# A change to a kernel

A Trainium2 kernel in raw Bass. Each change is traced through the code before it is run; then its result is given, and at the end why.

## The inputs

From the reference program:

~~~python
D_MODEL = 1024
BATCH = 1
SEQ = 1024
DEPTH = 1
N_HEADS = 8
HEAD_DIM = 64
ATTN_WIDTH = N_HEADS * HEAD_DIM
IDX_HEADS = 8
IDX_DIM = 64
INDEX_TOPK_MAX = 256
CONV_WIDTH = 512
CONV_GROUPS = 8
CONV_K = 3
N_BRANCHES = 2
D_FF = 2816
FFN_CONV_K = 3
Q_BLOCK = 64
EPS = 1e-6
kernel_name = "hybrid_gated_dsa_shortconv_convffn"
SPLIT_SIZES = (
    ATTN_WIDTH,
    ATTN_WIDTH,
    ATTN_WIDTH,
    IDX_HEADS * IDX_DIM,
    IDX_DIM,
    IDX_HEADS,
    CONV_WIDTH,
    CONV_WIDTH,
    CONV_WIDTH,
    N_BRANCHES * D_MODEL,
)
IN_COLS = sum(SPLIT_SIZES)
_drawn_inputs = setup_inputs
def setup_inputs(seed: int = 0) -> dict:
    key = jax.random.key(seed)
    ks = jax.random.split(key, 16)
    f32 = jnp.float32
    def nrm(k, shape, scale):
        return jax.random.normal(k, shape, f32) * scale
    return {
        "x": jax.random.normal(ks[0], (BATCH, SEQ, D_MODEL), f32),
        "norm_mix_g": 1.0 + nrm(ks[1], (DEPTH, D_MODEL), 0.02),
        "w_in": nrm(ks[2], (DEPTH, D_MODEL, IN_COLS), D_MODEL ** -0.5),
        "b_gate": nrm(ks[3], (DEPTH, N_BRANCHES * D_MODEL), 0.02),
        "w_attn_out": nrm(ks[4], (DEPTH, ATTN_WIDTH, D_MODEL), ATTN_WIDTH ** -0.5),
        "conv_w": nrm(ks[5], (DEPTH, CONV_K, CONV_WIDTH), CONV_K ** -0.5),
        "w_conv_out": nrm(ks[6], (DEPTH, CONV_WIDTH, D_MODEL), CONV_WIDTH ** -0.5),
        "w_o": nrm(ks[7], (DEPTH, D_MODEL, D_MODEL), D_MODEL ** -0.5),
        "norm_ffn_g": 1.0 + nrm(ks[8], (DEPTH, D_MODEL), 0.02),
        "w_up": nrm(ks[9], (DEPTH, D_MODEL, 2 * D_FF), D_MODEL ** -0.5),
        "ffn_conv_w": nrm(ks[10], (DEPTH, FFN_CONV_K, 2 * D_FF), FFN_CONV_K ** -0.5),
        "w_down": nrm(ks[11], (DEPTH, D_FF, D_MODEL), D_FF ** -0.5),
        "norm_final_g": 1.0 + nrm(ks[12], (D_MODEL,), 0.02),
    }
def setup_inputs(seed=0):
    import zlib
    import numpy as np
    out = dict(_drawn_inputs(seed))
    spreads = {}
    factors = {'b_gate': 8.0, 'norm_ffn_g': 4.434, 'norm_final_g': 2.894}
    for name, (base, spread) in spreads.items():
        noise = np.random.default_rng([zlib.crc32(name.encode()), seed]).standard_normal(out[name].shape)
        drawn = base * np.exp(spread * noise) if base else spread * noise
        out[name] = __import__('jax').numpy.asarray(drawn.astype(out[name].dtype))
    for name, factor in factors.items():
        out[name] = (out[name] * factor).astype(out[name].dtype)
    return out
~~~

## The kernel

This version passes the check below. Parts that the changes do not touch are left out, as marked.

~~~python
from contextlib import ExitStack, contextmanager
import numpy as np
import concourse.bass as bass
from concourse import mybir
P = 128
D = 1024
S = 1024
DT = D // P
ST = S // P
NH = 8
HD = 64
PT_ = NH * HD // P
CW = 512
CT = CW // P
FF = 2816
FT = FF // P
TOPK = 256
EPS = 1e-6
HALF = 512
Q0, K0, V0 = 0, 512, 1024
IQ0, IK0, IW0 = 1536, 2048, 2112
CH0, CB0, CC0, G0 = 2120, 2632, 3144, 3656
PAIRS = ST * PT_
C_IKW = 0
C_IQ = 1
C_CONV = 5
C_GROUP = 17
C_Q = 29
C_K = 33
C_V = 37
C_GA = 41
C_AO = 49
C_WO = 53
C_FF = 61
N_CHUNKS = 127
T_GMIX, T_GFFN, T_GFIN, T_BIAS = 0, 8, 16, 24
T_CONV = 40
T_FCONV = T_CONV + 3 * CT
N_CONST = T_FCONV + 3 * 2 * FT
TAKEN = -3e38
ACAUSAL = -1e38
UNCHOSEN = -2e38
MASKED = -1e30
def mask_at(t):
    return P * t * (t + 1) // 2
def wide(w):
    return w // PT_ >= 4
def s_names(w):
    return [("s", w, 0), ("s", w, 1)] if wide(w) else [("s", w)]
def pt_names(w):
    return [("pt", w, 0), ("pt", w, 1)] if wide(w) else [("pt", w, 0)]
def tickets():
    order = ["n0_sum", "n0_bc", "ikw", *[("iq", p) for p in range(PT_)], "iw_tok"]
    order += [("dots", t, h) for t in range(2, ST) for h in range(NH)]
    order += [("conv", n) for n in range(3 * CT)]
    for j in range(4):
        order += [("gc", 2 * j), ("gc", 2 * j + 1), ("co", 2 * j), ("co", 2 * j + 1)]
    order += [("q", p) for p in range(PT_)] + [("k", p) for p in range(PT_)]
    order += [("v", 0)]
    for p in range(1, PT_):
        order += [("v", p), ("vt", p - 1)]
    order += [("ga", 0), ("vt", PT_ - 1)] + [("ga", e) for e in range(1, DT)]
    order += s_names(0) + s_names(1)
    for w in range(PAIRS + 1):
        if w < PAIRS:
            order += pt_names(w)
        if w + 2 < PAIRS:
            order += s_names(w + 2)
        if w >= 1:
            order += [("o", w - 1)]
    order += [("ao", e) for e in range(DT)] + [("wo", e) for e in range(DT)]
    order += ["n1_sum", "n1_bc"]
    order += [("up", 0, m) for m in range(4)]
    for g in range(1, FT // 2):
        order += [("up", g, m) for m in range(4)] + [("dn", g - 1, e) for e in range(DT)]
    order += [("dn", FT // 2 - 1, e) for e in range(DT)]
    order += ["n2_sum", "n2_bc"]
    return {name: n for n, name in enumerate(order)}
def build(nc, xT, wts, consts, outT, bc_dram, ga_dram):
    f32, f32r = mybir.dt.float32, mybir.dt.float32r
    ALU, ACT = mybir.AluOpType, mybir.ActivationFunctionType
    ds = bass.ds
    U = tickets()
    scale = float(HD) ** -0.5
    iw_scale = float(NH) ** -0.5 * float(HD) ** -0.5
    KB = 1024
    base = 16512
    X = base
    Q = X + 64 * KB
    M = Q + 80 * KB
    W = M + 18 * KB
    G = W + 28 * KB
    Z = G + 8 * KB
    def at(name, shape, dt, where):
        return nc.alloc_sbuf_tensor_at(name, [P, *shape], dt, offset=where)
# ... lines 96 to 100 left out
    ident = at("ident", [P], f32, Z + 1024)
    ones = at("ones", [P], f32, Z + 1536)
    small = at("small", [64], f32, Z + 2048)
    iw_tok = at("iw_tok", [ST, NH], f32, Z + 2304)
    att_small = at("att_small", [4, 4], f32, Z + 2560)
    top8 = at("top8", [8], f32, Z + 2624)
    xn_hi = at("xn_hi", [DT, S], f32r, X)
    xn_lo = at("xn_lo", [DT, S], f32r, X + 32 * KB)
    x_in = at("x_in", [DT, S], f32, Q)
# ... lines 110 to 122 left out
    q_raw = at("q_raw", [PT_, S], f32, Q)
    k_hi = at("k_hi", [PT_, S], f32r, Q + 16 * KB)
    k_lo = at("k_lo", [PT_, S], f32r, Q + 32 * KB)
    v_hi = at("v_hi", [ST, NH * HD], f32r, Q + 48 * KB)
    v_lo = at("v_lo", [ST, NH * HD], f32r, Q + 64 * KB)
    mask = at("mask", [ST * (ST + 1) // 2 * P], f32, M)
    probs = at("probs", [2, 2, S], f32, X)
    qs_hi = at("qs_hi", [2, PT_, P], f32r, X + 16 * KB)
    qs_lo = at("qs_lo", [2, PT_, P], f32r, X + 20 * KB)
    pt_hi = at("pt_hi", [2, ST, 2 * P], f32r, X + 32 * KB)
    pt_lo = at("pt_lo", [2, ST, 2 * P], f32r, X + 48 * KB)
    at_hi = at("at_hi", [PT_, S], f32r, X + 32 * KB)
    at_lo = at("at_lo", [PT_, S], f32r, X + 48 * KB)
    gate_in = at("gate_in", [2, 2, S], f32, M)
# ... lines 137 to 145 left out
    with ctx:
        pair = [ctx.enter_context(nc.psum_tensor(f"pair{i}", [P, S], f32)) for i in range(4)]
        def sem(name):
            return ctx.enter_context(nc.semaphore(name))
# ... lines 150 to 153 left out
        out_ready = sem("out_ready")
# ... lines 155 to 167 left out
        ga_stored = [sem("ga_stored0"), sem("ga_stored1")]
        k_staged, k_lo_done, v_staged, v_lo_done = sem("k_staged"), sem("k_lo_done"), sem("v_staged"), sem("v_lo_done")
        qs_hi_done, qs_lo_done = sem("qs_hi_done"), sem("qs_lo_done")
        exp_done, recip_done, probs_done = sem("exp_done"), sem("recip_done"), sem("probs_done")
        pt_hi_done, at_hi_done, at_lo_done = sem("pt_hi_done"), sem("at_hi_done"), sem("at_lo_done")
        gate_loaded = [sem("gate_loaded0"), sem("gate_loaded1")]
        merged, mg_hi_done, mg_lo_done = sem("merged"), sem("mg_hi_done"), sem("mg_lo_done")
# ... lines 175 to 178 left out
        block = ctx.enter_context(nc.Block())
        def wait_output(eng, name, more=0):
            eng.wait_ge(out_ready, U[name] + 1 + more)
        def wait_evacuated(eng, name, laps=0):
            eng.wait_ge(evacuated[U[name] % 4], U[name] // 4 + 1 + laps)
        def psum(name):
            return pair[U[name] % 4]
        def freed(name):
            return evacuated[U[name] % 4]
        def logits_of(w, a):
            n = (w // PT_ + 1) * P
            return (("s", w, a), slice(0, n)) if wide(w) else (("s", w), slice(a * HALF, a * HALF + n))
        last_of = [("ikw")] + [("iq", p) for p in range(PT_)] + [("conv", n) for n in range(12)]
        for j in range(4):
            last_of += [("gc", 2 * j), ("gc", 2 * j + 1), ("co", 2 * j + 1)]
        last_of += [("q", p) for p in range(4)] + [("k", p) for p in range(4)] + [("v", p) for p in range(4)]
# ... lines 195 to 201 left out
        def _(sp):
            def load_chunk(c, lap=None):
                if c >= 3:
                    sp.wait_ge(w_lo_done, c - 2 + (0 if lap is None else 12 * lap))
                src = wts[c] if lap is None else wts[ds(c + 12 * lap, 1)].rearrange("a p n -> p (a n)")
                sp.dma_start(w_raw[:, c % 3].rearrange("p a b -> p (a b)"), src).then_inc(w_loaded[c % 3], 16)
# ... lines 208 to 210 left out
            for c in range(C_AO + 5):
# ... lines 212 to 218 left out
                if 0 <= e < DT:
                    wait_evacuated(sp, ("ga", e))
                    sp.dma_start(ga_dram[e], stage[:, e % 2]).then_inc(ga_stored[e % 2], 16)
            wait_evacuated(sp, s_names(PAIRS - 1)[-1])
            for n in range(2):
                sp.wait_ge(bc_stored[n], 16 * DT // 2)
                sp.wait_ge(ga_stored[n], 16 * DT // 2)
            for e in range(DT):
                if e >= 2:
                    sp.wait_ge(merged, e - 1)
                sp.dma_start(gate_in[:, e % 2, 0], ga_dram[e]).then_inc(gate_loaded[e % 2], 16)
                sp.dma_start(gate_in[:, e % 2, 1], bc_dram[e]).then_inc(gate_loaded[e % 2], 16)
                if e == 1:
                    wait_evacuated(sp, ("o", PAIRS - 1))
                    for d in range(DT):
                        sp.dma_start(h[:, d], xT[d]).then_inc(x_loaded[d], 16)
            for c in range(C_AO + 5, C_FF + 6):
                load_chunk(c)
# ... lines 237 to 239 left out
            for d in range(DT):
                sp.wait_ge(out_scaled, d + 1)
                sp.dma_start(outT[d], nrm_x[:, d % 2]).then_inc(out_stored[d % 2], 16)
            for n in range(2):
                sp.wait_ge(out_stored[n], 16 * DT // 2)
        @block.tensor
        def _(pe):
            def take_pair(name, more=0, laps=0):
                if U[name] >= 4:
                    pe.wait_ge(evacuated[U[name] % 4], U[name] // 4 + laps)
            def three(out, w_h, w_l, x_h, x_l, first, last):
                nc.tensor.matmul(out, w_h, x_h, start=first, stop=False)
                nc.tensor.matmul(out, w_h, x_l, start=False, stop=False)
                return nc.tensor.matmul(out, w_l, x_h, start=False, stop=last)
            def product(name, slot, blocks, x_h, x_l, each_k=None):
                for half in range(2):
                    cols = slice(half * HALF, (half + 1) * HALF)
                    for n, b in enumerate(blocks):
                        if each_k is not None and half == 0:
                            each_k(n)
                        last = three(psum(name)[:, cols], w_hi[:, slot, b], w_lo[:, slot, b],
                                     x_h(n)[:, cols], x_l(n)[:, cols], n == 0, n == len(blocks) - 1)
                last.then_inc(out_ready, 1)
            def chunk(c, names, x_h, x_l, each_k=None, lap=None, laps_psum=0):
                pe.wait_ge(w_lo_done, c + 1 + (0 if lap is None else 12 * lap))
                per = 8 // len(names)
                for n, name in enumerate(names):
                    take_pair(name, laps=laps_psum)
                    product(name, c % 2, range(n * per, (n + 1) * per), x_h, x_l, each_k)
# ... lines 269 to 285 left out
            def from_xn():
                return (lambda k: xn_hi[:, k]), (lambda k: xn_lo[:, k])
# ... lines 288 to 323 left out
            def v_transposes(p):
                take_pair(("vt", p))
                wait_evacuated(pe, ("v", p))
                for t in range(ST):
                    last = nc.tensor.transpose(psum(("vt", p))[:, t * P:(t + 1) * P],
                                               stage[:, 0, t * P:(t + 1) * P], ident[:])
                last.then_inc(out_ready, 1)
            for p in range(PT_):
                chunk(C_V + p, [("v", p)], *from_xn())
# ... lines 333 to 335 left out
            v_transposes(PT_ - 1)
            for e in range(1, DT):
                chunk(C_GA + e, [("ga", e)], *from_xn())
            def logits(w):
                t, p = divmod(w, PT_)
                pe.wait_ge(qs_lo_done, t + 1)
                for name in s_names(w):
                    take_pair(name)
                for a in range(2):
                    r = slice(HD * a, HD * a + HD)
                    name, c = logits_of(w, a)
                    for k0 in range(0, (t + 1) * P, HALF):
                        k1 = min(k0 + HALF, (t + 1) * P)
                        last = three(psum(name)[:, c.start + k0:c.start + k1],
                                     qs_hi[r, t % 2, p], qs_lo[r, t % 2, p],
                                     k_hi[r, p, k0:k1], k_lo[r, p, k0:k1], True, True)
                    if wide(w) or a == 1:
                        last.then_inc(out_ready, 1)
            def transpose_probs(w):
                for b, name in enumerate(pt_names(w)):
                    take_pair(name)
                    for a in range(2):
                        pe.wait_ge(probs_done, 2 * w + a + 1)
                        for kb in range(4 * b, min(4 * b + 4, w // PT_ + 1)):
                            col = (2 * (kb - 4 * b) + a) * P
                            last = nc.tensor.transpose(psum(name)[:, col:col + P],
                                                       probs[:, w % 2, a, kb * P:(kb + 1) * P], ident[:])
                    last.then_inc(out_ready, 1)
            def probs_times_v(w):
                t, p = divmod(w, PT_)
                take_pair(("o", w))
                for name in pt_names(w):
                    wait_evacuated(pe, name)
                for kb in range(t + 1):
                    last = three(psum(("o", w))[:, 0:2 * P], v_hi[:, kb, p * P:(p + 1) * P],
                                 v_lo[:, kb, p * P:(p + 1) * P], pt_hi[:, w % 2, kb], pt_lo[:, w % 2, kb],
                                 kb == 0, kb == t)
                last.then_inc(out_ready, 1)
            pe.wait_ge(k_lo_done, PT_)
            pe.wait_ge(v_lo_done, PT_)
            logits(0)
            logits(1)
            for w in range(PAIRS + 1):
                if w < PAIRS:
                    transpose_probs(w)
                if w + 2 < PAIRS:
                    logits(w + 2)
                if w >= 1:
                    probs_times_v(w - 1)
            for j in range(4):
                chunk(C_AO + j, [("ao", 2 * j), ("ao", 2 * j + 1)], lambda k: at_hi[:, k], lambda k: at_lo[:, k],
                      each_k=(lambda k: pe.wait_ge(at_lo_done, k + 1)) if j == 0 else None)
            for e in range(DT):
                chunk(C_WO + e, [("wo", e)], lambda k: mg_hi[:, k], lambda k: mg_lo[:, k],
                      each_k=(lambda k: pe.wait_ge(mg_lo_done, k + 1)) if e == 0 else None)
            norm(1)
            def up(g, c, more=None, laps=0):
                for m in range(4):
                    chunk(c + m, [("up", g, m)], lambda k: xm_hi[:, k], lambda k: xm_lo[:, k],
                          each_k=(lambda k: pe.wait_ge(norm_lo, DT + k + 1)) if g == 0 and m == 0 else None,
                          lap=more, laps_psum=laps)
            def down(g, c, more=None, laps=0):
                pe.wait_ge(u_lo_done, 2 * g + 2 + (0 if more is None else 4 * more))
                for n in range(2):
                    chunk(c + n, [("dn", g, 4 * n + e) for e in range(4)],
                          lambda k: u_hi[:, g % 2, k], lambda k: u_lo[:, g % 2, k], lap=more, laps_psum=laps)
# ... lines 402 to 409 left out
        def _(act):
            A = nc.scalar
            def split(c, lap=None):
                act.wait_ge(w_loaded[c % 3], 16 * (c // 3 + 1) + (0 if lap is None else 64 * lap))
                if c >= 2:
                    wait_output(act, last_of[c - 2], 0 if lap is None else 24 * lap)
                A.copy(w_hi[:, c % 2], w_raw[:, c % 3]).then_inc(w_hi_done, 1)
            def norm(n, src, arrived):
                for d in range(DT):
                    arrived(d)
                    if DT * n + d >= 2:
                        act.wait_ge(acc_done, DT * n + d - 1)
                    A.activation(stage[:, d % 2], src[:, d], ACT.Square).then_inc(square_done, 1)
                act.wait_ge(var_done, n + 1)
                A.activation(small[:, 8:16], small[:, 0:8], ACT.Sqrt).then_inc(sqrt_done, 1)
            def norm_split(n, hi):
                for d in range(DT):
                    act.wait_ge(scaled_done, DT * n + d + 1)
                    A.copy(hi[:, d], nrm_x[:, d % 2]).then_inc(norm_hi, 1)
            def after(c):
                split(c + 2)
# ... lines 431 to 455 left out
            def conv_hi(p):
                act.wait_ge(conv_step, 5 * (p + 1))
                A.copy(cv_hi[:, p], conv_b[:, p]).then_inc(conv_hi_done, 1)
# ... lines 459 to 502 left out
            def v_split(p):
                wait_output(act, ("vt", p))
                src = psum(("vt", p))[:].rearrange("p (t c) -> p t c", c=P)
                if p:
                    act.wait_ge(v_lo_done, p)
                A.copy(stage[:, 1], psum(("vt", p))[:]).then_inc(v_staged, 1)
                A.copy(v_hi[:, :, p * P:(p + 1) * P], src).then_inc(freed(("vt", p)), 1)
# ... lines 510 to 519 left out
            for e in range(DT):
# ... lines 521 to 528 left out
                A.activation(stage[:, e % 2], psum(("ga", e))[:], ACT.Sigmoid,
                             bias=const[:, T_BIAS + e:T_BIAS + e + 1]).then_inc(freed(("ga", e)), 1)
                after(C_GA + e)
            def q_split(t):
                if t == 0:
                    wait_output(act, ("ga", DT - 1))
                else:
                    wait_output(act, s_names(PT_ * (t - 1))[-1])
                A.copy(qs_hi[:, t % 2], q_raw[:, :, t * P:(t + 1) * P]).then_inc(qs_hi_done, 1)
            def exponentials(w, a):
                n = (w // PT_ + 1) * P
                x = probs[:, w % 2, a, 0:n]
                wait_evacuated(act, logits_of(w, a)[0])
                k = 2 * (w % 2) + a
                A.activation(x, x, ACT.Exp, scale=-1.0, bias=att_small[:, 0, k:k + 1],
                             accum_out=att_small[:, 1, k:k + 1]).then_inc(exp_done, 1)
            def probs_hi(w, b):
                n = 2 * P * (min(4 * b + 4, w // PT_ + 1) - 4 * b)
                name = ("pt", w, b)
                wait_output(act, name)
                if w >= 2:
                    wait_output(act, ("o", w - 2))
                A.copy(pt_hi[:, w % 2, 4 * b:4 * b + n // (2 * P)], psum(name)[:, 0:n]).then_inc(pt_hi_done, 1)
            def outputs(w):
                t, p = divmod(w, PT_)
                name = ("o", w)
                wait_output(act, name)
                cols = slice(t * P, (t + 1) * P)
                A.copy(q_raw[0:HD, p, cols], psum(name)[0:HD, 0:P])
                A.copy(q_raw[HD:P, p, cols], psum(name)[HD:P, P:2 * P]).then_inc(freed(name), 1)
            q_split(0)
            exponentials(0, 0)
            exponentials(0, 1)
            for w in range(PAIRS + 2):
                if w >= 2:
                    outputs(w - 2)
                if w < PAIRS:
                    probs_hi(w, 0)
                if w + 1 < PAIRS:
                    exponentials(w + 1, 0)
                if w < PAIRS and wide(w):
                    probs_hi(w, 1)
                if w + 1 < PAIRS:
                    exponentials(w + 1, 1)
                if w % PT_ == 1 and w // PT_ + 1 < ST:
                    q_split(w // PT_ + 1)
            wait_evacuated(act, ("o", PAIRS - 1))
            for p in range(PT_):
                A.copy(at_hi[:, p], q_raw[:, p]).then_inc(at_hi_done, 1)
            for e in range(DT):
                act.wait_ge(merged, e + 1)
                A.copy(mg_hi[:, e], stage[:, e % 2]).then_inc(mg_hi_done, 1)
                if e % 2:
                    after(C_AO + e // 2)
            def h_ready(e):
                wait_evacuated(act, ("wo", e))
                if e == 0:
                    act.wait_ge(mg_lo_done, DT)
# ... lines 587 to 596 left out
            def tap2(g, m, col, more=0, laps=0, wait_slot=True):
                wait_output(act, ("up", g, m), more)
                A.activation(ff_t[:, m], psum(("up", g, m))[:], ACT.Copy, scale=const[:, col]).then_inc(tap2_done, 1)
# ... lines 600 to 619 left out
            def ffn_hi(g, a, groups, j):
                act.wait_ge(ff_done, 2 * groups + a + 1)
                A.copy(u_hi[:, g % 2, a], ff_t[:, 2 * a + 1]).then_inc(u_hi_done, 1)
# ... lines 623 to 640 left out
        def _(pool):
            G_ = nc.gpsimd
            def lo(c, lap=None):
                pool.wait_ge(w_hi_done, c + 1 + (0 if lap is None else 12 * lap))
                G_.tensor_tensor(w_lo[:, c % 2], w_raw[:, c % 3], w_hi[:, c % 2].bitcast(f32),
                                 ALU.subtract).then_inc(w_lo_done, 1)
# ... lines 647 to 690 left out
            def v_lo_part(p):
                pool.wait_ge(v_staged, p + 1)
                wait_evacuated(pool, ("vt", p))
                G_.tensor_tensor(v_lo[:, :, p * P:(p + 1) * P],
                                 stage[:, 1].rearrange("p (t c) -> p t c", c=P),
                                 v_hi[:, :, p * P:(p + 1) * P].bitcast(f32), ALU.subtract).then_inc(v_lo_done, 1)
            for p in range(PT_):
                lo(C_V + p + 2)
# ... lines 699 to 701 left out
            v_lo_part(PT_ - 1)
            for c in range(C_GA + 3, C_AO + 2):
                lo(c)
            for v in range(2 * PAIRS):
                w, a = divmod(v, 2)
                x = probs[:, w % 2, a, 0:(w // PT_ + 1) * P]
                k = 2 * (w % 2) + a
                pool.wait_ge(recip_done, v + 1)
                G_.tensor_scalar(x, x, att_small[:, 2, k:k + 1], None, ALU.mult).then_inc(probs_done, 1)
            for c in range(C_AO + 2, C_FF + 6):
                lo(c)
            def u_lo_part(g, a, n):
                pool.wait_ge(u_hi_done, n)
                G_.tensor_tensor(u_lo[:, g % 2, a], ff_t[:, 2 * a + 1], u_hi[:, g % 2, a].bitcast(f32),
                                 ALU.subtract).then_inc(u_lo_done, 1)
            u_lo_part(0, 0, 1)
            u_lo_part(0, 1, 2)
# ... lines 719 to 728 left out
        def _(dve):
            V = nc.vector
            steps = {}
            def step(s, ins):
                steps[s.name] = steps.get(s.name, 0) + 1
                ins.then_inc(s, 1)
                dve.wait_ge(s, steps[s.name])
            def accumulate(n, d):
                dve.wait_ge(square_done, DT * n + d + 1)
                if DT * n + d:
                    dve.wait_ge(acc_done, DT * n + d)
                if d == 0:
                    if n:
                        wait_output(dve, f"n{n - 1}_sum")
                    V.tensor_copy(nrm_acc[:], stage[:, 0]).then_inc(acc_done, 1)
                else:
                    V.tensor_tensor(nrm_acc[:], nrm_acc[:], stage[:, d % 2], ALU.add).then_inc(acc_done, 1)
# ... lines 746 to 770 left out
                def low(d):
                    dve.wait_ge(norm_hi, DT * n + d + 1)
                    V.tensor_tensor(lo_[:, d], nrm_x[:, d % 2], hi[:, d].bitcast(f32),
                                    ALU.subtract).then_inc(norm_lo, 1)
# ... lines 775 to 829 left out
            def choose(t):
                score = mask[:, mask_at(t):mask_at(t + 1)]
                V.tensor_scalar(score, score, UNCHOSEN, MASKED, ALU.is_gt, ALU.mult).then_inc(mask_done, 1)
            def convolve(p):
                for n in range(3):
                    wait_evacuated(dve, ("conv", 3 * p + n))
                def tap(k):
                    return const[:, T_CONV + k * CT + p:T_CONV + k * CT + p + 1]
                u, y, b = conv_c[:, p], conv_h[:, p], conv_b[:, p]
                step(conv_step, V.tensor_tensor(u, u, y, ALU.mult))
                step(conv_step, V.tensor_scalar(y, u, tap(2), None, ALU.mult))
                step(conv_step, V.scalar_tensor_tensor(y[:, 1:S], u[:, 0:S - 1], tap(1), y[:, 1:S], ALU.mult, ALU.add))
                step(conv_step, V.scalar_tensor_tensor(y[:, 2:S], u[:, 0:S - 2], tap(0), y[:, 2:S], ALU.mult, ALU.add))
                step(conv_step, V.tensor_tensor(b, b, y, ALU.mult))
            ROUNDS = TOPK // 8
# ... lines 845 to 855 left out
            for t in range(5, ST):
                topk_rounds(t, ROUNDS)
                choose(t)
            dve.wait_ge(mask_done, ST - 2)
            def q_split(t):
                dve.wait_ge(qs_hi_done, t + 1)
                V.tensor_tensor(qs_lo[:, t % 2], q_raw[:, :, t * P:(t + 1) * P], qs_hi[:, t % 2].bitcast(f32),
                                ALU.subtract).then_inc(qs_lo_done, 1)
            def masked_max(w, a):
                t = w // PT_
                n = (t + 1) * P
                name, cols = logits_of(w, a)
                wait_output(dve, name)
                if w >= 2:
                    wait_output(dve, pt_names(w - 2)[-1])
                k = 2 * (w % 2) + a
                ins = V.tensor_tensor_reduce(out=probs[:, w % 2, a, 0:n], in0=psum(name)[:, cols],
                                             in1=mask[:, mask_at(t):mask_at(t + 1)], scale=-scale, scalar=3e38,
                                             op0=ALU.add, op1=ALU.min, accum_out=att_small[:, 0, k:k + 1])
                if wide(w) or a == 1:
                    ins.then_inc(freed(name), 1)
            def reciprocal(w, a):
                k = 2 * (w % 2) + a
                dve.wait_ge(exp_done, 2 * w + a + 1)
                V.reciprocal(att_small[:, 2, k:k + 1], att_small[:, 1, k:k + 1]).then_inc(recip_done, 1)
            pt_seen = [0]
            def probs_lo(w, b):
                n = 2 * P * (min(4 * b + 4, w // PT_ + 1) - 4 * b)
                blocks = slice(4 * b, 4 * b + n // (2 * P))
                name = ("pt", w, b)
                pt_seen[0] += 1
                dve.wait_ge(pt_hi_done, pt_seen[0])
                V.tensor_tensor(pt_lo[:, w % 2, blocks], psum(name)[:, 0:n], pt_hi[:, w % 2, blocks].bitcast(f32),
                                ALU.subtract).then_inc(freed(name), 1)
            q_split(0)
            for a in range(2):
                masked_max(0, a)
            for a in range(2):
                reciprocal(0, a)
            for w in range(PAIRS):
                more = w + 1 < PAIRS
                if more:
                    masked_max(w + 1, 0)
                    if not wide(w + 1):
                        masked_max(w + 1, 1)
                probs_lo(w, 0)
                if more:
                    if wide(w + 1):
                        masked_max(w + 1, 1)
                    reciprocal(w + 1, 0)
                if wide(w):
                    probs_lo(w, 1)
                if more:
                    reciprocal(w + 1, 1)
                if w % PT_ == 1 and w // PT_ + 1 < ST:
                    q_split(w // PT_ + 1)
            for p in range(PT_):
                dve.wait_ge(at_hi_done, p + 1)
                V.tensor_tensor(at_lo[:, p], q_raw[:, p], at_hi[:, p].bitcast(f32), ALU.subtract).then_inc(at_lo_done, 1)
            def merge_lo(e):
                dve.wait_ge(mg_hi_done, e + 1)
                V.tensor_tensor(mg_lo[:, e], stage[:, e % 2], mg_hi[:, e].bitcast(f32),
                                ALU.subtract).then_inc(mg_lo_done, 1)
            for e in range(DT):
                wait_output(dve, ("ao", e))
# ... lines 921 to 930 left out
            def add_to_h(name, e, more=0):
                wait_output(dve, name, more)
                V.tensor_tensor(h[:, e], psum(name)[:], h[:, e], ALU.add).then_inc(freed(name), 1)
# ... lines 934 to 941 left out
            def conv_taps(g, m, groups, i=None):
                j = 0 if i is None else i
                base_col = T_FCONV + 12 * g + 3 * m
                def tap(k):
                    return const[:, base_col + k:base_col + k + 1] if i is None else const[:, ds(base_col + k + 24 * i, 1)]
                t, src = ff_t[:, m], psum(("up", g, m))
                dve.wait_ge(tap2_done, 4 * groups + m + 1)
                V.scalar_tensor_tensor(t[:, 1:S], src[:, 0:S - 1], tap(1), t[:, 1:S], ALU.mult,
                                       ALU.add).then_inc(tap1_done, 1)
                dve.wait_ge(tap1_done, 4 * groups + m + 1)
                V.scalar_tensor_tensor(t[:, 2:S], src[:, 0:S - 2], tap(0), t[:, 2:S], ALU.mult,
                                       ALU.add).then_inc(freed(("up", g, m)), 1)
            def gate_times_value(g, a, groups, i=None):
                j = 0 if i is None else i
                dve.wait_ge(silu_done, 2 * groups + a + 1)
                wait_evacuated(dve, ("up", g, 2 * a + 1), 6 * j)
                V.tensor_tensor(ff_t[:, 2 * a + 1], ff_t[:, 2 * a + 1], stage[:, a], ALU.mult).then_inc(ff_done, 1)
            def ffn_group(g, i=None):
                groups = g if i is None else g + 2 * i
                conv_taps(g, 0, groups, i)
                conv_taps(g, 1, groups, i)
                gate_times_value(g, 0, groups, i)
                conv_taps(g, 2, groups, i)
                conv_taps(g, 3, groups, i)
                gate_times_value(g, 1, groups, i)
# ... lines 967 to 987 left out
    def cols(w, c0):
        return w[:, c0:c0 + P].reshape(-1, P, P).transpose(1, 0, 2)
# ... lines 990 to 996 left out
    def two(w, j):
        return np.concatenate([cols(w, (2 * j) * P), cols(w, (2 * j + 1) * P)], axis=1)
# ... lines 999 to 1005 left out
    def up(g):
        return [cols(w_up, c) for a in range(2) for c in ((2 * g + a) * P, FF + (2 * g + a) * P)]
    def down(g):
        rows = w_down[2 * g * P:(2 * g + 2) * P]
        return [np.concatenate([cols(rows, (4 * n + e) * P) for e in range(4)], axis=1) for n in range(2)]
# ... lines 1011 to 1015 left out
def kernel(**inputs):
# ... lines 1017 to 1022 left out
    def per_channel(v):
        return v.reshape(-1, P).T
# ... lines 1025 to 1032 left out
    ins = [nc.dram_tensor(n, v.shape, f32, kind="ExternalInput").ap() for n, v in arrays.items()]
    out = nc.dram_tensor("outT_dram", (DT, P, S), f32, kind="ExternalOutput").ap()
    bc_dram = nc.dram_tensor("bc_dram", (DT, P, S), f32, kind="Internal").ap()
    ga_dram = nc.dram_tensor("ga_dram", (DT, P, S), f32, kind="Internal").ap()
# ... lines 1037 to 1041 left out
~~~

## The check

Each version is built for the chip and then run in the instruction-level simulator with its race detector on. The run must end, and the outputs must be finite and agree with the reference within bounds. A version can fail by a data race, a semaphore race, a deadlock, NaN or inf, wrong values, a read of memory that it has not written, or a refusal by the build. The simulator fills memory that was never written with NaN and refuses most reads of bytes that still belong to an earlier tile.

## Change 1, to the kernel above

~~~diff
--- before.py
+++ after.py
@@ -48,7 +48,7 @@
 def s_names(w):
     return [("s", w, 0), ("s", w, 1)] if wide(w) else [("s", w)]
 def pt_names(w):
-    return [("pt", w, 0), ("pt", w, 1)] if wide(w) else [("pt", w, 0)]
+    return [("pt", w, 0), ("pt", w, 1)] if wide(w) else [("pt", w)]
 def tickets():
     order = ["n0_sum", "n0_bc", "ikw", *[("iq", p) for p in range(PT_)], "iw_tok"]
     order += [("dots", t, h) for t in range(2, ST) for h in range(NH)]
@@ -62,12 +62,13 @@
     order += [("ga", 0), ("vt", PT_ - 1)] + [("ga", e) for e in range(1, DT)]
     order += s_names(0) + s_names(1)
     for w in range(PAIRS + 1):
-        if w < PAIRS:
-            order += pt_names(w)
-        if w + 2 < PAIRS:
-            order += s_names(w + 2)
+        t, p = divmod(w, PT_)
+        a, b = (pt_names(w) if w < PAIRS else []), (s_names(w + 2) if w + 2 < PAIRS else [])
+        order += a[:1] + b[:1] + a[1:] + b[1:]
         if w >= 1:
             order += [("o", w - 1)]
+        if p == PT_ - 1:
+            order += [("sums", t)]
     order += [("ao", e) for e in range(DT)] + [("wo", e) for e in range(DT)]
     order += ["n1_sum", "n1_bc"]
     order += [("up", 0, m) for m in range(4)]
@@ -102,8 +103,10 @@
     ones = at("ones", [P], f32, Z + 1536)
     small = at("small", [64], f32, Z + 2048)
     iw_tok = at("iw_tok", [ST, NH], f32, Z + 2304)
-    att_small = at("att_small", [4, 4], f32, Z + 2560)
-    top8 = at("top8", [8], f32, Z + 2624)
+    negmax = at("negmax", [4], f32, Z + 2560)
+    sums = at("sums", [2, NH], f32, Z + 2560 + 16)
+    top8 = at("top8", [8], f32, Z + 2656)
+    recips = at("recips", [2, NH], f32, Z + 2688)
     xn_hi = at("xn_hi", [DT, S], f32r, X)
     xn_lo = at("xn_lo", [DT, S], f32r, X + 32 * KB)
     x_in = at("x_in", [DT, S], f32, Q)
@@ -129,8 +132,10 @@
     probs = at("probs", [2, 2, S], f32, X)
     qs_hi = at("qs_hi", [2, PT_, P], f32r, X + 16 * KB)
     qs_lo = at("qs_lo", [2, PT_, P], f32r, X + 20 * KB)
-    pt_hi = at("pt_hi", [2, ST, 2 * P], f32r, X + 32 * KB)
-    pt_lo = at("pt_lo", [2, ST, 2 * P], f32r, X + 48 * KB)
+    rc_wide = at("rc_wide", [2, PT_, P], f32, X + 24 * KB)
+    rc_tok = at("rc_tok", [2, PT_, P], f32, X + 28 * KB)
+    pt_hi = at("pt_hi", [2, ST, 2, P], f32r, X + 32 * KB)
+    pt_lo = at("pt_lo", [2, ST, 2, P], f32r, X + 48 * KB)
     at_hi = at("at_hi", [PT_, S], f32r, X + 32 * KB)
     at_lo = at("at_lo", [PT_, S], f32r, X + 48 * KB)
     gate_in = at("gate_in", [2, 2, S], f32, M)
@@ -168,7 +173,8 @@
         ga_stored = [sem("ga_stored0"), sem("ga_stored1")]
         k_staged, k_lo_done, v_staged, v_lo_done = sem("k_staged"), sem("k_lo_done"), sem("v_staged"), sem("v_lo_done")
         qs_hi_done, qs_lo_done = sem("qs_hi_done"), sem("qs_lo_done")
-        exp_done, recip_done, probs_done = sem("exp_done"), sem("recip_done"), sem("probs_done")
+        exp_done, recip_done = sem("exp_done"), sem("recip_done")
+        rc_widened, at_scaled = sem("rc_widened"), sem("at_scaled")
         pt_hi_done, at_hi_done, at_lo_done = sem("pt_hi_done"), sem("at_hi_done"), sem("at_lo_done")
         gate_loaded = [sem("gate_loaded0"), sem("gate_loaded1")]
         merged, mg_hi_done, mg_lo_done = sem("merged"), sem("mg_hi_done"), sem("mg_lo_done")
@@ -188,6 +194,9 @@
         def logits_of(w, a):
             n = (w // PT_ + 1) * P
             return (("s", w, a), slice(0, n)) if wide(w) else (("s", w), slice(a * HALF, a * HALF + n))
+        def transposed(w, a):
+            n = (w // PT_ + 1) * P
+            return (("pt", w, a), slice(0, n)) if wide(w) else (("pt", w), slice(a * HALF, a * HALF + n))
         last_of = [("ikw")] + [("iq", p) for p in range(PT_)] + [("conv", n) for n in range(12)]
         for j in range(4):
             last_of += [("gc", 2 * j), ("gc", 2 * j + 1), ("co", 2 * j + 1)]
@@ -336,30 +345,30 @@
             v_transposes(PT_ - 1)
             for e in range(1, DT):
                 chunk(C_GA + e, [("ga", e)], *from_xn())
-            def logits(w):
+            def logits(w, a):
                 t, p = divmod(w, PT_)
-                pe.wait_ge(qs_lo_done, t + 1)
-                for name in s_names(w):
+                r = slice(HD * a, HD * a + HD)
+                name, c = logits_of(w, a)
+                if a == 0:
+                    pe.wait_ge(qs_lo_done, t + 1)
+                if wide(w) or a == 0:
                     take_pair(name)
-                for a in range(2):
-                    r = slice(HD * a, HD * a + HD)
-                    name, c = logits_of(w, a)
-                    for k0 in range(0, (t + 1) * P, HALF):
-                        k1 = min(k0 + HALF, (t + 1) * P)
-                        last = three(psum(name)[:, c.start + k0:c.start + k1],
-                                     qs_hi[r, t % 2, p], qs_lo[r, t % 2, p],
-                                     k_hi[r, p, k0:k1], k_lo[r, p, k0:k1], True, True)
-                    if wide(w) or a == 1:
-                        last.then_inc(out_ready, 1)
-            def transpose_probs(w):
-                for b, name in enumerate(pt_names(w)):
+                for k0 in range(0, (t + 1) * P, HALF):
+                    k1 = min(k0 + HALF, (t + 1) * P)
+                    last = three(psum(name)[:, c.start + k0:c.start + k1],
+                                 qs_hi[r, t % 2, p], qs_lo[r, t % 2, p],
+                                 k_hi[r, p, k0:k1], k_lo[r, p, k0:k1], True, True)
+                if wide(w) or a == 1:
+                    last.then_inc(out_ready, 1)
+            def transpose_probs(w, a):
+                name, c = transposed(w, a)
+                if wide(w) or a == 0:
                     take_pair(name)
-                    for a in range(2):
-                        pe.wait_ge(probs_done, 2 * w + a + 1)
-                        for kb in range(4 * b, min(4 * b + 4, w // PT_ + 1)):
-                            col = (2 * (kb - 4 * b) + a) * P
-                            last = nc.tensor.transpose(psum(name)[:, col:col + P],
-                                                       probs[:, w % 2, a, kb * P:(kb + 1) * P], ident[:])
+                pe.wait_ge(exp_done, 2 * w + a + 1)
+                for kb in range(w // PT_ + 1):
+                    last = nc.tensor.transpose(psum(name)[:, c.start + kb * P:c.start + (kb + 1) * P],
+                                               probs[:, w % 2, a, kb * P:(kb + 1) * P], ident[:])
+                if wide(w) or a == 1:
                     last.then_inc(out_ready, 1)
             def probs_times_v(w):
                 t, p = divmod(w, PT_)
@@ -368,20 +377,37 @@
                     wait_evacuated(pe, name)
                 for kb in range(t + 1):
                     last = three(psum(("o", w))[:, 0:2 * P], v_hi[:, kb, p * P:(p + 1) * P],
-                                 v_lo[:, kb, p * P:(p + 1) * P], pt_hi[:, w % 2, kb], pt_lo[:, w % 2, kb],
-                                 kb == 0, kb == t)
+                                 v_lo[:, kb, p * P:(p + 1) * P],
+                                 pt_hi[:, w % 2, kb].rearrange("p a q -> p (a q)"),
+                                 pt_lo[:, w % 2, kb].rearrange("p a q -> p (a q)"), kb == 0, kb == t)
+                last.then_inc(out_ready, 1)
+            def reciprocals(t):
+                name = ("sums", t)
+                take_pair(name)
+                pe.wait_ge(rc_widened, t + 1)
+                for p in range(PT_):
+                    last = nc.tensor.transpose(psum(name)[:, p * P:(p + 1) * P], rc_wide[:, t % 2, p], ident[:])
                 last.then_inc(out_ready, 1)
             pe.wait_ge(k_lo_done, PT_)
             pe.wait_ge(v_lo_done, PT_)
-            logits(0)
-            logits(1)
+            for w in range(2):
+                for a in range(2):
+                    logits(w, a)
             for w in range(PAIRS + 1):
-                if w < PAIRS:
-                    transpose_probs(w)
-                if w + 2 < PAIRS:
-                    logits(w + 2)
+                if w < PAIRS and wide(w):
+                    for a in range(2):
+                        transpose_probs(w, a)
+                        if w + 2 < PAIRS:
+                            logits(w + 2, a)
+                elif w < PAIRS:
+                    for a in range(2):
+                        transpose_probs(w, a)
+                    for a in range(2):
+                        logits(w + 2, a)
                 if w >= 1:
                     probs_times_v(w - 1)
+                if w % PT_ == PT_ - 1:
+                    reciprocals(w // PT_)
             for j in range(4):
                 chunk(C_AO + j, [("ao", 2 * j), ("ao", 2 * j + 1)], lambda k: at_hi[:, k], lambda k: at_lo[:, k],
                       each_k=(lambda k: pe.wait_ge(at_lo_done, k + 1)) if j == 0 else None)
@@ -536,19 +562,21 @@
                     wait_output(act, s_names(PT_ * (t - 1))[-1])
                 A.copy(qs_hi[:, t % 2], q_raw[:, :, t * P:(t + 1) * P]).then_inc(qs_hi_done, 1)
             def exponentials(w, a):
-                n = (w // PT_ + 1) * P
-                x = probs[:, w % 2, a, 0:n]
+                t, p = divmod(w, PT_)
+                x = probs[:, w % 2, a, 0:(t + 1) * P]
                 wait_evacuated(act, logits_of(w, a)[0])
-                k = 2 * (w % 2) + a
-                A.activation(x, x, ACT.Exp, scale=-1.0, bias=att_small[:, 0, k:k + 1],
-                             accum_out=att_small[:, 1, k:k + 1]).then_inc(exp_done, 1)
-            def probs_hi(w, b):
-                n = 2 * P * (min(4 * b + 4, w // PT_ + 1) - 4 * b)
-                name = ("pt", w, b)
+                if t >= 2 and p == 0 and a == 0:
+                    act.wait_ge(recip_done, t - 1)
+                k, c = 2 * (w % 2) + a, 2 * p + a
+                A.activation(x, x, ACT.Exp, scale=-1.0, bias=negmax[:, k:k + 1],
+                             accum_out=sums[:, t % 2, c:c + 1]).then_inc(exp_done, 1)
+            def probs_hi(w, a):
+                name, c = transposed(w, a)
                 wait_output(act, name)
-                if w >= 2:
+                if w >= 2 and a == 0:
                     wait_output(act, ("o", w - 2))
-                A.copy(pt_hi[:, w % 2, 4 * b:4 * b + n // (2 * P)], psum(name)[:, 0:n]).then_inc(pt_hi_done, 1)
+                A.copy(pt_hi[:, w % 2, 0:w // PT_ + 1, a],
+                       psum(name)[:, c].rearrange("p (k q) -> p k q", q=P)).then_inc(pt_hi_done, 1)
             def outputs(w):
                 t, p = divmod(w, PT_)
                 name = ("o", w)
@@ -556,23 +584,30 @@
                 cols = slice(t * P, (t + 1) * P)
                 A.copy(q_raw[0:HD, p, cols], psum(name)[0:HD, 0:P])
                 A.copy(q_raw[HD:P, p, cols], psum(name)[HD:P, P:2 * P]).then_inc(freed(name), 1)
+            def reciprocals(t):
+                wait_output(act, ("sums", t))
+                if t >= 2:
+                    act.wait_ge(at_scaled, t - 1)
+                A.copy(rc_tok[:, t % 2].rearrange("p a b -> p (a b)"),
+                       psum(("sums", t))[:, 0:PT_ * P]).then_inc(freed(("sums", t)), 1)
             q_split(0)
-            exponentials(0, 0)
-            exponentials(0, 1)
+            for w in range(2):
+                for a in range(2):
+                    exponentials(w, a)
             for w in range(PAIRS + 2):
                 if w >= 2:
                     outputs(w - 2)
+                    if (w - 2) % PT_ == PT_ - 1:
+                        reciprocals((w - 2) // PT_)
                 if w < PAIRS:
-                    probs_hi(w, 0)
-                if w + 1 < PAIRS:
-                    exponentials(w + 1, 0)
-                if w < PAIRS and wide(w):
-                    probs_hi(w, 1)
-                if w + 1 < PAIRS:
-                    exponentials(w + 1, 1)
-                if w % PT_ == 1 and w // PT_ + 1 < ST:
+                    for a in range(2):
+                        probs_hi(w, a)
+                if w + 2 < PAIRS:
+                    for a in range(2):
+                        exponentials(w + 2, a)
+                if w % PT_ == 0 and w // PT_ + 1 < ST:
                     q_split(w // PT_ + 1)
-            wait_evacuated(act, ("o", PAIRS - 1))
+            act.wait_ge(at_scaled, ST)
             for p in range(PT_):
                 A.copy(at_hi[:, p], q_raw[:, p]).then_inc(at_hi_done, 1)
             for e in range(DT):
@@ -702,12 +737,23 @@
             v_lo_part(PT_ - 1)
             for c in range(C_GA + 3, C_AO + 2):
                 lo(c)
-            for v in range(2 * PAIRS):
-                w, a = divmod(v, 2)
-                x = probs[:, w % 2, a, 0:(w // PT_ + 1) * P]
-                k = 2 * (w % 2) + a
-                pool.wait_ge(recip_done, v + 1)
-                G_.tensor_scalar(x, x, att_small[:, 2, k:k + 1], None, ALU.mult).then_inc(probs_done, 1)
+            def widen(t):
+                pool.wait_ge(recip_done, t + 1)
+                if t >= 2:
+                    wait_output(pool, ("sums", t - 2))
+                G_.tensor_copy(rc_wide[:, t % 2].rearrange("p a (b c) -> p (a b) c", c=HD),
+                               recips[:, t % 2].unsqueeze(2).to_broadcast([P, NH, HD])).then_inc(rc_widened, 1)
+            def scale_outputs(t):
+                wait_evacuated(pool, ("sums", t))
+                for p in range(PT_):
+                    wait_evacuated(pool, ("o", PT_ * t + p))
+                x = q_raw[:, :, t * P:(t + 1) * P]
+                G_.tensor_tensor(x, x, rc_tok[:, t % 2], ALU.mult).then_inc(at_scaled, 1)
+            for t in range(ST):
+                widen(t)
+                if t:
+                    scale_outputs(t - 1)
+            scale_outputs(ST - 1)
             for c in range(C_AO + 2, C_FF + 6):
                 lo(c)
             def u_lo_part(g, a, n):
@@ -867,48 +913,39 @@
                 name, cols = logits_of(w, a)
                 wait_output(dve, name)
                 if w >= 2:
-                    wait_output(dve, pt_names(w - 2)[-1])
+                    wait_output(dve, transposed(w - 2, a)[0])
                 k = 2 * (w % 2) + a
                 ins = V.tensor_tensor_reduce(out=probs[:, w % 2, a, 0:n], in0=psum(name)[:, cols],
                                              in1=mask[:, mask_at(t):mask_at(t + 1)], scale=-scale, scalar=3e38,
-                                             op0=ALU.add, op1=ALU.min, accum_out=att_small[:, 0, k:k + 1])
+                                             op0=ALU.add, op1=ALU.min, accum_out=negmax[:, k:k + 1])
                 if wide(w) or a == 1:
                     ins.then_inc(freed(name), 1)
-            def reciprocal(w, a):
-                k = 2 * (w % 2) + a
-                dve.wait_ge(exp_done, 2 * w + a + 1)
-                V.reciprocal(att_small[:, 2, k:k + 1], att_small[:, 1, k:k + 1]).then_inc(recip_done, 1)
-            pt_seen = [0]
-            def probs_lo(w, b):
-                n = 2 * P * (min(4 * b + 4, w // PT_ + 1) - 4 * b)
-                blocks = slice(4 * b, 4 * b + n // (2 * P))
-                name = ("pt", w, b)
-                pt_seen[0] += 1
-                dve.wait_ge(pt_hi_done, pt_seen[0])
-                V.tensor_tensor(pt_lo[:, w % 2, blocks], psum(name)[:, 0:n], pt_hi[:, w % 2, blocks].bitcast(f32),
-                                ALU.subtract).then_inc(freed(name), 1)
+            def probs_lo(w, a):
+                name, c = transposed(w, a)
+                blocks = slice(0, w // PT_ + 1)
+                dve.wait_ge(pt_hi_done, 2 * w + a + 1)
+                ins = V.tensor_tensor(pt_lo[:, w % 2, blocks, a],
+                                      psum(name)[:, c].rearrange("p (k q) -> p k q", q=P),
+                                      pt_hi[:, w % 2, blocks, a].bitcast(f32), ALU.subtract)
+                if wide(w) or a == 1:
+                    ins.then_inc(freed(name), 1)
             q_split(0)
-            for a in range(2):
-                masked_max(0, a)
-            for a in range(2):
-                reciprocal(0, a)
+            for w in range(2):
+                for a in range(2):
+                    masked_max(w, a)
             for w in range(PAIRS):
-                more = w + 1 < PAIRS
-                if more:
-                    masked_max(w + 1, 0)
-                    if not wide(w + 1):
-                        masked_max(w + 1, 1)
-                probs_lo(w, 0)
-                if more:
-                    if wide(w + 1):
-                        masked_max(w + 1, 1)
-                    reciprocal(w + 1, 0)
-                if wide(w):
-                    probs_lo(w, 1)
-                if more:
-                    reciprocal(w + 1, 1)
-                if w % PT_ == 1 and w // PT_ + 1 < ST:
-                    q_split(w // PT_ + 1)
+                t, p = divmod(w, PT_)
+                if p == PT_ - 1:
+                    dve.wait_ge(exp_done, NH * (t + 1))
+                    if t >= 2:
+                        dve.wait_ge(rc_widened, t - 1)
+                    V.reciprocal(recips[:, t % 2], sums[:, t % 2]).then_inc(recip_done, 1)
+                for a in range(2):
+                    probs_lo(w, a)
+                    if w + 2 < PAIRS:
+                        masked_max(w + 2, a)
+                if p == 0 and t + 1 < ST:
+                    q_split(t + 1)
             for p in range(PT_):
                 dve.wait_ge(at_hi_done, p + 1)
                 V.tensor_tensor(at_lo[:, p], q_raw[:, p], at_hi[:, p].bitcast(f32), ALU.subtract).then_inc(at_lo_done, 1)
~~~

### Trace

1. Hunks in order.
 - `pt_names`: the narrow name becomes `("pt", w)`.
 - `tickets`: pt and s tickets interleave per head, and `("sums", t)` follows `("o", 4t+2)` at w = 4t+3.
 - Small tiles: `negmax`, `sums`, `top8`, `recips` in Z.
 - `rc_wide`, `rc_tok` at X+24 KB and X+28 KB; `pt_hi`/`pt_lo` gain a head axis.
 - Semaphores: `probs_done` goes; `rc_widened`, `at_scaled` arrive.
 - New helper `transposed`.
 - PE: `logits(w, a)`, `transpose_probs(w, a)`, `reciprocals(t)`.
 - ACT: exponentials two w ahead, per-head `probs_hi`, `reciprocals`, `q_split` at w%4 == 0.
 - Pool: `widen`, `scale_outputs`.
 - DVE: one reciprocal per t, per-head `probs_lo`, `masked_max` two ahead.

2. Bytes in Z. `negmax` is 16 B at 2560..2576, `sums` is 2·8·4 = 64 B at 2576..2640, `top8` 2656..2688, `recips` 2688..2752. No overlap among these. In X, `qs_lo` is 4 KB at 20..24 KB, `rc_wide` 24..28, `rc_tok` 28..32, `pt_hi` from 32. They abut without overlapping.

3. Does the PE issue in ticket order? Narrow w=0: tickets pt(0), s(2); PE runs both transposes, then both logits. w=14: pt(14), s(16,0), s(16,1); the `elif` branch gives the same. w=16: pt(16,0), s(18,0), pt(16,1), s(18,1), as in the wide branch. w=31: pt(31,0), pt(31,1), o(30), sums(7). w=32: o(31). Each name increments `out_ready` once, so the numbering matches.

4. Can `masked_max(w+2, a)` overwrite live `probs` or `negmax`? It waits for `transposed(w, a)` output; the PE transposed only after `exp_done >= 2w+a+1`, so the Exp reader of `negmax[k]` is finished too. For narrow w the output increment comes after head 1, covering both heads.

5. `sums` reuse: `exponentials(4t, 0)` waits `recip_done >= t-1`, meaning reciprocals 0..t-2 are done; slot t%2 was last read by t-2. `recips` reuse waits `rc_widened >= t-1`; `rc_wide` waits for sums(t-2) output; `rc_tok` waits `at_scaled >= t-1`. All four counts cover the previous user of the slot.

6. Do ACT and DVE meet in a bank of a narrow pt pair? Head 0 lies in columns 0..511 and head 1 in 512..1023, which are different 2 KiB banks. `probs_hi(w,1)` beside `probs_lo(w,0)` is therefore apart, and same-head accesses are ordered by `pt_hi_done >= 2w+a+1`.

7. Operands: `widen` and `scale_outputs` touch only SBUF on GpSimd, which the Trainium skill requires since that engine has no PSUM access. Shapes [P,8,64] and [P,4,128] agree on both sides. The transposed `rc_wide[:, t%2, p]` puts head a's reciprocal on partitions 64a..64a+63, where `outputs` writes head a.

8. `q_split(t+1)` on ACT at w=4t waits for s(4t)'s last output. The slot's earlier readers are logits up to 4t-1, issued ahead on the PE. `logits(4t+4, 0)` comes at PE trip 4t+2, after the DVE can issue `q_split` in trip 4t. No stall there.

9. Question: with four PSUM pairs, is each ticket n-4 evacuated by something that does not itself await n? Narrow, w=4t+3: let sums(t) be K. Then pt(4t+4)=K+1, s(4t+6)=K+2, o(4t+3)=K+3, pt(4t+5)=K+4. The last needs sums(t) evacuated. ACT does that in its trip 4t+5: `outputs(4t+3)` then `reciprocals(t)`, both before `probs_hi(4t+5)`. Its input o(4t+3) is K+3, already issued. For t = 0, 1, 2 this closes.

10. The first wide trip, t=3. PE trip 15 ends with o(14), sums(3)=K. Trip 16 gives pt(16,0)=K+1, s(18,0)=K+2, pt(16,1)=K+3, s(18,1)=K+4, o(15)=K+5. `logits(18, 1)` runs `take_pair(("s", 18, 1))`, which waits `evacuated[U%4] >= U//4`. K and K+4 share a pair, so that count needs sums(3)'s increment.

11. Who gives that increment? Only ACT: `A.copy(rc_tok...).then_inc(freed(("sums", t)), 1)`. The call is `if (w - 2) % PT_ == PT_ - 1: reciprocals((w - 2) // PT_)`; for t=3 this is w-2 = 15, so ACT trip 17. It sits behind `outputs(15)`, which does `wait_output(act, ("o", 15))`. o(15) is K+5, issued on the PE after the blocked K+4. Its `out_ready` threshold cannot be met while the PE waits.

12. A second chain closes the same loop. ACT trip 16 holds `exponentials(18, 1)`, which waits for ("s",18,1) evacuated. That comes from DVE `masked_max(18, 1)`, which waits for the s(18,1) output, ticket K+4 again. ACT cannot even enter trip 17.

13. Could another increment lift `evacuated[K%4]` to the threshold? Every ticket on that pair frees it once: `masked_max` and `probs_lo` increment only when `wide(w) or a == 1`, `outputs` only on its second copy. The previous user K-4 supplies U//4 - 1 for s(18,1). The count stays one short.

14. Does the stall arise only on some timings? Each engine's waits are in program order: the PE waits for ACT's sums(3) copy, and that copy stands behind waits on a later PE result. No timing lets either side move. Earlier trips complete by step 9, and `widen(3)` is available: DVE trip 15 waits `exp_done >= 32`, and ACT issues `exponentials(15, 1)` in trip 13. So sums(3) is computed but never copied out.

15. Other places: `at_hi` writes over `pt_hi` after `at_scaled >= 8`, which implies o(31) was read. The omitted lines of `norm`, `norm_rms`, `norm_scale`, `topk_rounds`, `ffn_group`, `pack` and `kernel` do not contain the waits of this cycle. No race was found in the narrow trips before it. The forecast is a certain deadlock at PE trip 16, where `take_pair(("s", 18, 1))` needs the sums(3) pair that ACT frees only after o(15).

Verdict before the run: it deadlocks (chance of passing: 3 in 100).

### Result

The version was refused by the build.

~~~text
AssertionError: SBUF tensor sums_59 offset=221840 not aligned to 32
  line 1074, in kernel: build(nc, *ins, out, bc_dram, ga_dram)
  line 107, in build: sums = at("sums", [2, NH], f32, Z + 2560 + 16)
  line 96, in at: return nc.alloc_sbuf_tensor_at(name, [P, *shape], dt, offset=where)
~~~

## Trying a fix

The build refuses `sums` because its byte offset, 221840, is not a multiple of 32. The printed sizes give Z = 219264, which is 32 * 6852, and the added line places `sums` at Z + 2560 + 16. Step 2 checked overlap only. A repair needs 64 aligned bytes between `negmax`, ending at 2576, and `top8`, at 2656: 2592 fits exactly. `negmax`, `top8` and `recips` are already aligned. The refusal hid the deadlock of steps 10 to 12, so ACT must free sums(t) before waiting for o(4t+3). Trip 4t+4 can do so, right after `outputs(4t+2)`. Moreover, `scale_outputs(7)` reads `rc_tok` after o(31) is evacuated, while SP loads `h` on that event; `h` likely shares those bytes, so its load should wait for `at_scaled`.

~~~diff
--- before.py
+++ after.py
@@ -105,5 +105,5 @@
     iw_tok = at("iw_tok", [ST, NH], f32, Z + 2304)
     negmax = at("negmax", [4], f32, Z + 2560)
-    sums = at("sums", [2, NH], f32, Z + 2560 + 16)
+    sums = at("sums", [2, NH], f32, Z + 2592)
     top8 = at("top8", [8], f32, Z + 2656)
     recips = at("recips", [2, NH], f32, Z + 2688)
@@ -239,5 +239,5 @@
                 sp.dma_start(gate_in[:, e % 2, 1], bc_dram[e]).then_inc(gate_loaded[e % 2], 16)
                 if e == 1:
-                    wait_evacuated(sp, ("o", PAIRS - 1))
+                    sp.wait_ge(at_scaled, ST)
                     for d in range(DT):
                         sp.dma_start(h[:, d], xT[d]).then_inc(x_loaded[d], 16)
@@ -598,6 +598,6 @@
                 if w >= 2:
                     outputs(w - 2)
-                    if (w - 2) % PT_ == PT_ - 1:
-                        reciprocals((w - 2) // PT_)
+                    if (w - 1) % PT_ == PT_ - 1:
+                        reciprocals((w - 1) // PT_)
                 if w < PAIRS:
                     for a in range(2):
~~~

`sums` fills 2592..2656, aligned and clear of `top8`. ACT trip 4t+4 now frees sums(t), whose inputs come from DVE and PE trip 4t+3, so K+4's pair can be freed before o(4t+3) in narrow and wide trips. Trip 32 frees sums(7). `at_scaled >= 8` includes o(31) and the last `rc_tok` read. What remains is the left-out allocations that may touch the new tiles, and a further build rule on the broadcast or the strided copies. Chance of passing: 80 in 100.

The patched version passed the check.

The run confirms that the three hunks together pass the check; the patched version was not run on a chip. Moving `sums` cures the refusal, and no part of the change is given up. The other two hunks were never tested alone, so neither the deadlock nor a race on `h` is proven by a run. That `h` shares bytes with `rc_tok` is a guess at a left-out line; if it does not, `sp.wait_ge(at_scaled, ST)` only delays the load of `h`.

## Why change 1 failed

The rule that decides the case comes from the message: called as it is here in `at`, the allocator takes an SBUF tensor only at an offset that is a multiple of 32. The Trainium skill's SBUF page, under operand start alignment, asks only for a multiple of the element size, 4 bytes for fp32, which the refused offset meets, so the allocator is stricter than that page. Before the change, `att_small` held the negated maxima, the sums and the reciprocals of the attention in one tile at `Z + 2560`, and its columns needed no offsets of their own.

On a chip. The build refuses this version, so no program exists and nothing reaches a chip.

The trace in hindsight. Step 2 went wrong: it asked only about overlap, assuming that any free byte range is a legal tile offset. The printed layout hinted at the rule. The small tiles' offsets in the passing code, 1024, 1536, 2048, 2304, 2560 and 2624 from `Z`, are all multiples of 32, and `+ 16` broke that pattern.

The deadlock of steps 10 to 14 recounts correctly from the code, but the failing version never ran, because the build refuses it first. The patched version does not have that cycle: the condition on `(w - 1)` puts the copy of `("sums", 3)` in ACT trip 16, before `probs_hi(16, 0)` and with no wait for `("o", 15)`.

Step 15's list of other places left out SP. The load of `h` still waited only for `("o", PAIRS - 1)` to be evacuated, although the last `scale_outputs` comes after that. The address of `h` is not printed, so whether the old wait was a race cannot be settled from this page.

To carry over. When a change places SBUF tensors at hand-computed offsets, reduce each absolute offset modulo 32, the allocator's rule in this message, as well as checking overlap. Do it before tracing semaphores, since a refused build comes before any deadlock.
